# A change to a kernel

A Trainium2 kernel in raw Bass. Each change is traced through the code before it is run; then its result is given, and at the end why.

## The inputs

From the reference program:

~~~python
D_MODEL = 1024
BATCH = 1
SEQ = 512
DEPTH = 2
N_EVEN = (DEPTH + 1) // 2
N_ODD = DEPTH // 2
NORM_EPS = 1e-6
SSD_HEAD_DIM = 64
SSD_HEADS = 16
SSD_GROUPS = 2
SSD_HEADS_PER_GROUP = SSD_HEADS // SSD_GROUPS
SSD_STATE = 128
SSD_CHUNK = 128
CONV_WIDTH = 4
D_SSM = SSD_HEADS * SSD_HEAD_DIM
CONV_DIM = D_SSM + 2 * SSD_GROUPS * SSD_STATE
GLA_HEADS = 4
GLA_KEY_DIM = D_MODEL // 2
GLA_VAL_DIM = D_MODEL
GLA_HEAD_K = GLA_KEY_DIM // GLA_HEADS
GLA_HEAD_V = GLA_VAL_DIM // GLA_HEADS
GLA_GATE_RANK = 16
GLA_GATE_NORM = 16.0
GLA_CHUNK = 64
IN_SIZES = (D_SSM, CONV_DIM, SSD_HEADS, GLA_KEY_DIM, GLA_KEY_DIM, GLA_VAL_DIM, GLA_VAL_DIM, GLA_GATE_RANK)
IN_COLS = sum(IN_SIZES)
MIX_WIDTH = D_SSM + GLA_VAL_DIM
MLA_HEADS = 16
MLA_NOPE = 64
MLA_ROPE = 32
MLA_V = 64
MLA_Q_RANK = 384
MLA_KV_RANK = 256
ROPE_THETA = 10000.0
ATTN_BLOCK = 128
FFN_HIDDEN = -(-(8 * D_MODEL) // (3 * 256)) * 256
DEPTH_2 = 1
HG_HEADS = 8
HG_DK = 128
HG_DV = 128
HG_CHUNK = 64
RET_HEADS = 4
def setup_inputs(seed=0):
    out = dict(first_inputs(seed))
    for name, value in second_inputs(seed + 1).items():
        if name != "x":
            out[name + "_2"] = value
    return out
def setup_inputs(seed=0):
    import zlib
    import numpy as np
    out = dict(_drawn_inputs(seed))
    spreads = {}
    factors = {'ssd_norm': 2.933,
     'gla_norm': 3.985,
     'mix_norm_odd': 5.926,
     'q_lora_norm': 8.0,
     'kv_lora_norm': 6.973,
     'q_nope_norm': 8.0,
     'q_rope_norm': 8.0,
     'k_nope_norm': 8.0,
     'k_rope_norm': 8.0,
     'norm_mix_w_2': 3.226,
     'hg_norm_w_2': 24.043,
     'norm_ffn_w_2': 27.424,
     'final_norm_w_2': 7.752}
    for name, (base, spread) in spreads.items():
        noise = np.random.default_rng([zlib.crc32(name.encode()), seed]).standard_normal(out[name].shape)
        drawn = base * np.exp(spread * noise) if base else spread * noise
        out[name] = jnp.asarray(drawn.astype(out[name].dtype))
    for name, factor in factors.items():
        out[name] = (out[name] * factor).astype(out[name].dtype)
    return out
~~~

## The kernel

This version passes the check below. Parts that the changes do not touch are left out, as marked.

~~~python
import math
from contextlib import ExitStack, nullcontext
import numpy as np
import concourse.bass as bass
from concourse import mybir
F32 = mybir.dt.float32
F32R = mybir.dt.float32r
I32 = mybir.dt.int32
U32 = mybir.dt.uint32
ALU = mybir.AluOpType
ACT = mybir.ActivationFunctionType
AX = mybir.AxisListType
P = 128
T = 512
D = 1024
DT = D // P
# ... lines 17 to 21 left out
PARTS = 4096
LOG_AND_EXP = "natural_log_exp_and_others"
SLOT = PARTS // 2
class Tally:
    def __init__(self, nc, ctx, name):
        self.sem = ctx.enter_context(nc.semaphore(name))
        self.base = 0
    def at(self, n):
        return self.base + n
    def close(self, n):
        self.base += n
class Chain:
    def __init__(self, tally, engine):
        self.tally, self.engine, self.n = tally, engine, 0
# ... lines 36 to 39 left out
    def close(self):
        self.tally.close(self.n)
# ... lines 42 to 54 left out
    for name, top, low in (("q_sum_even", 1.5, 3.0), ("q_sum_odd", 3.0, 1.5)):
        out[name] = np.where(s[None, :] < 64, top, low).astype(f) * out["ones64"]
    keep = np.ones((P, T), f)
# ... lines 58 to 65 left out
    scale = f(96.0 ** -0.5)
# ... lines 67 to 87 left out
    return np.concatenate(m, axis=1).astype(np.int32)
# ... lines 89 to 108 left out
        self.ring = self.sb(ctx, "ring", [P, PARTS])
        self.w_hi = self.sb(ctx, "w_hi", [P, PARTS], F32R)
        self.w_lo = self.sb(ctx, "w_lo", [P, PARTS], F32R)
        self.cols = self.sb(ctx, "cols_sb", [P, COL_W])
        self.basic = self.sb(ctx, "basic", [P, 3 * P])
        self.eps = self.sb(ctx, "eps", [P, 1])
# ... lines 115 to 119 left out
        self.ps = ctx.enter_context(nc.psum_tensor("ps", [P, 8, T], F32))
        def tally(name):
            return Tally(nc, ctx, name)
        self.loaded = tally("loaded")
        self.slot0_loaded = tally("slot0_loaded")
        self.slot1_loaded = tally("slot1_loaded")
        self.mm_done = tally("mm_done")
        self.bank_free = tally("bank_free")
# ... lines 128 to 130 left out
        self.piece_free = tally("piece_free")
        self.hi_done = tally("hi_done")
        self.lo_done = tally("lo_done")
# ... lines 134 to 136 left out
        self.summed = tally("summed")
# ... lines 138 to 158 left out
        self.g_ready = tally("g_ready")
# ... lines 160 to 170 left out
    def tally(self, name):
        self.n_tallies += 1
        return self.spent.pop() if self.spent else Tally(self.nc, self.ctx, f"{name}_{self.n_tallies}")
    def spend(self, n, *tallies):
        for t in tallies:
            t.close(n)
        self.spent += tallies
# ... lines 178 to 180 left out
        at, n = CONST_AT[name]
# ... lines 182 to 184 left out
    at = CONST_AT["ident"][0]
# ... lines 186 to 240 left out
def occupy(c, pe, bank, n):
    for _ in range(n):
        pe.matmul(c.ps[:, bank, 0:3 * P], c.ident, c.basic[:, 0:3 * P], start=True, stop=True)
# ... lines 244 to 246 left out
    act.activation(rs, rs, ACT.Ln, bias=c.eps[:], scale=1.0 / width).then_inc(c.log_done.sem, 1)
    act.wait_ge(c.log_done.sem, c.log_done.at(1))
    act.activation(rs, rs, ACT.Exp, scale=-0.5).then_inc(c.rstd_done.sem, 1)
# ... lines 250 to 263 left out
    def high(self, act, k):
        c = self.c
        act.activation(c.h_hi[:, k, :], c.xT[:, k, :], ACT.Copy, scale=self.weight(k)).then_inc(c.input_high.sem, 1)
    def low(self, dve, k):
        c = self.c
        dve.wait_ge(c.input_high.sem, c.input_high.at(k + 1))
        dve.scalar_tensor_tensor(c.h_lo[:, k, :], c.xT[:, k, :], self.weight(k), c.h_hi[:, k, :].bitcast(F32),
                                 ALU.mult, ALU.subtract).then_inc(c.input_low.sem, 1)
# ... lines 272 to 294 left out
        act.activation(rs, rs, ACT.Ln, bias=c.eps[:], scale=1.0 / D).then_inc(c.log_done.sem, 1)
# ... lines 296 to 319 left out
    at = slice(SLOT, SLOT + width)
# ... lines 321 to 324 left out
    at = slice(SLOT, SLOT + width)
# ... lines 326 to 332 left out
        self.hi, self.lo = halves or ((lambda k: c.h_hi[:, k, :]), (lambda k: c.h_lo[:, k, :]))
        self.whole = whole if whole is not None else c.sb(ctx, "whole", [P, 4, T])
        self.made, self.high, self.low, self.odd_low = c.normal_made, c.normal_high, c.normal_low, c.normal_odd_low
    def close(self):
        self.made.close(DT)
        self.high.close(DT)
        self.low.close(DT - len(self.BY_POOL))
        self.odd_low.close(len(self.BY_POOL))
# ... lines 341 to 368 left out
        def low(k):
            dve.wait_ge(self.high.sem, self.high.at(k + 1))
            dve.tensor_tensor(self.lo(k), self.whole[:, k % 4, :], self.hi(k).bitcast(F32), ALU.subtract
                              ).then_inc(self.low.sem, 1)
# ... lines 373 to 390 left out
def first_pieces(w):
    return [w[m, :, :] for m in range(min(2, w.shape[0]))]
def halves(w):
    return [w[0, :, 0:D], w[0, :, D:2 * D]]
def first_pieces_tokens(w):
    return [w[0, :, 0:2 * T], w[0, :, 2 * T:4 * T] if w.shape[2] > 2 * T else w[1, :, 0:2 * T]]
def start_pieces(c, block, then, more=None):
    then = then or []
# ... lines 399 to 402 left out
        for s, piece in enumerate(then):
# ... lines 404 to 409 left out
        for s, piece in enumerate(then):
# ... lines 411 to 417 left out
    for s, piece in enumerate(then or []):
        at = slice(s * SLOT, s * SLOT + piece.shape[1])
# ... lines 420 to 422 left out
    pe.matmul(out, w_hi, x_hi, start=start, stop=False)
    pe.matmul(out, w_hi, x_lo, start=False, stop=False)
    return pe.matmul(out, w_lo, x_hi, start=False, stop=stop)
def low_last(c, pe, out, w_hi, w_lo, x_hi, x_lo, n, start, stop, low):
    for k in range(n):
        at = slice(k * P, (k + 1) * P)
# ... lines 429 to 432 left out
        mm = pe.matmul(out, w_lo[:, k * P:(k + 1) * P], x_hi(k), start=False, stop=stop and k == n - 1)
    return mm
def linear(c, w, kt, nb, hi, lo, dst, add=False, src=None, then=None, beside=None, root_of=None, normal=None,
# ... lines 436 to 443 left out
def linear_block(c, ctx, w, kt, nb, hi, lo, dst, add, src, then, beside, root_of, normal, more, extra=(), rest=0,
# ... lines 445 to 455 left out
    scaled, turned = scaled or takes, True
# ... lines 457 to 481 left out
    with opened(c, run) as block:
# ... lines 483 to 566 left out
        def _(pool):
# ... lines 568 to 596 left out
            def low_then(s):
                nw = then[s].shape[1]
                pool.wait_ge(c.hi_done.sem, c.hi_done.at(1 + s + total))
                pool.tensor_tensor(half(c.w_lo, s, nw), raw(s, nw), half(c.w_hi, s, nw).bitcast(F32), ALU.subtract
                                   ).then_inc(c.lo_done.sem, 1)
# ... lines 602 to 707 left out
    c.piece_free.close(-ahead)
    c.bank_free.close(nb + 2 if (tail or tokens_next) and not makes else nb)
def arrived(engine, loaded, m, s):
    engine.wait_ge(loaded[s].sem, loaded[s].at(16 - 8 * s) + m * 8)
def close_pieces(c, total, tail=True):
    c.slot0_loaded.close(16 * ((total + 1) // 2))
    c.slot1_loaded.close(16 * (total // 2))
# ... lines 715 to 721 stand in the diff
    total = nb * np_
    (loads, halved), c.started = c.started, (0, 0)
    steps = beside[1] if beside else []
    each = -(-len(steps) // total)
    flip = 0 if head else 1
    assert not steps or nb == 2
# ... lines 728 to 737 left out
    with opened(c, run) as block:
# ... lines 739 to 757 left out
        def _(pool):
            if not loads:
                pool.sem_inc(c.lo_done.sem, 2)
            def one(i, r, q, m, s):
                at = slice(s * SLOT, s * SLOT + wd)
                pool.wait_ge(c.hi_done.sem, c.hi_done.at(1) + m)
# ... lines 764 to 767 left out
        def _(pe):
            if head:
                pe.sem_inc(c.piece_free.sem, 2)
            def one(i, r, q, m, s, first=False):
                pe.wait_ge(c.lo_done.sem, c.lo_done.at(3) + m)
                for t in range(NCH):
                    if q == 0 and not first:
                        pe.wait_ge(c.bank_free.sem, c.bank_free.at(1 + t) + i * NCH)
                    tt = slice(t * P, (t + 1) * P)
                    for k in range(2):
                        at = slice(s * SLOT + k * T, s * SLOT + (k + 1) * T)
# ... lines 779 to 784 stand in the diff
            pieces(one, pe.Fori, 0 if head else 2 * np_)
            pe.wait_ge(c.bank_free.sem, c.bank_free.at(1 + nb * NCH))
            occupy(c, pe, 4 * flip, 3)
        @block.vector
        def _(dve):
            dve.sem_inc(c.bank_free.sem, 2 * NCH)
# ... lines 791 to 793 left out
            def one(i, r, q, m, s):
                if q < np_ - 1:
                    return
                dve.wait_ge(c.piece_free.sem, c.piece_free.at(3) + m)
                for t in range(NCH):
                    dve.tensor_scalar(dst[:, t, bass.ds(i * T, T)], c.ps[:, 4 * (r ^ flip) + t, :], c.rT[:, t:t + 1], None, ALU.mult
                                      ).then_inc(c.bank_free.sem, 1)
# ... lines 801 to 810 left out
class Beside:
    PARTS = 12
    def __init__(self, c, w, nb, hi, lo, dst, banks, then):
        self.c, self.w, self.nb, self.hi, self.lo, self.dst, self.banks, self.then = c, w, nb, hi, lo, dst, banks, then
        self.loaded = (c.slot0_loaded, c.slot1_loaded)
        self.scaled, self.curved = c.tally("tile_scaled"), c.tally("tile_silu")
        self.part = 0
    def close(self):
        c = self.c
        c.spend(self.nb, self.scaled, self.curved)
        close_pieces(c, self.nb)
        c.bank_free.close(self.nb + 2)
        c.started = (2, 1)
# ... lines 824 to 826 left out
        c, nb = self.c, self.nb
# ... lines 828 to 830 left out
        for s, piece in enumerate(self.then):
            sp.wait_ge(c.lo_done.sem, c.lo_done.at(nb + 1 + s))
            sp.dma_start(self.slot(c.ring, s), piece).then_inc(self.loaded[s].sem, 16)
    def high(self, act, m):
        c = self.c
        arrived(act, self.loaded, m, m % 2)
        act.wait_ge(c.piece_free.sem, c.piece_free.at(1 + m))
        act.copy(self.slot(c.w_hi, m), self.slot(c.ring, m)).then_inc(c.hi_done.sem, 1)
    def low(self, pool, m):
        c = self.c
        pool.wait_ge(c.hi_done.sem, c.hi_done.at(1 + m))
        pool.tensor_tensor(self.slot(c.w_lo, m), self.slot(c.ring, m), self.slot(c.w_hi, m).bitcast(F32), ALU.subtract
                           ).then_inc(c.lo_done.sem, 1)
    def low_then(self, pool):
        c = self.c
        pool.wait_ge(c.lo_done.sem, c.lo_done.at(2 + self.nb))
        pool.sem_inc(c.lo_done.sem, 2)
        self.low(pool, self.nb)
    def products(self, pe, parts):
# ... lines 850 to 868 left out
    def keep(self, act, m):
        c = self.c
        act.wait_ge(c.piece_free.sem, c.piece_free.at(3 + m))
        act.copy(self.dst(m), c.ps[:, self.banks[m % 2], :]).then_inc(c.bank_free.sem, 1)
        if m + 2 < self.nb:
            self.high(act, m + 2)
    def scale(self, pool, m):
        c = self.c
        pool.wait_ge(c.bank_free.sem, c.bank_free.at(3 + m))
        pool.tensor_tensor(self.dst(m), self.dst(m), c.r[:], ALU.mult).then_inc(self.scaled.sem, 1)
        if m + 2 < self.nb:
            self.low(pool, m + 2)
    def silu(self, act, m):
        act.wait_ge(self.scaled.sem, self.scaled.at(m + 1))
        act.activation(self.dst(m), self.dst(m), ACT.Silu).then_inc(self.curved.sem, 1)
# ... lines 884 to 888 left out
        self.summed, self.made, self.done = c.tally("conv_sum"), c.tally("conv_made"), c.tally("conv_silu")
# ... lines 890 to 921 left out
    def close(self):
        self.c.spend(3 * CONVT, self.summed)
        self.c.spend(CONVT, self.made, self.done)
NH, NG = 16, 2
CARRY = NCH - 1
OFF = [0, 512, 896, 1152]
WID = 1280
class StateSpace:
# ... lines 930 to 937 left out
        tally = c.tally
# ... lines 939 to 947 left out
    def rows(self, ctx):
# ... lines 949 to 953 left out
        self.keep = c.sb(ctx, "keep", [NH, T])
# ... lines 955 to 969 left out
            sp.dma_start(self.keep[:], c.const("keep")[0:NH, :]).then_inc(self.keep_loaded.sem, 16)
# ... lines 971 to 1049 left out
def ssd(c, z, xbc, state, then):
# ... lines 1051 to 1054 left out
    with ExitStack() as ctx:
        tally = c.tally
# ... lines 1057 to 1059 left out
        S = c.sb(ctx, "state", [P, NG, CARRY, T])
        cb_made, cb_kept, b_turned, b_kept = tally("cb_made"), tally("cb_kept"), tally("b_turned"), tally("b_kept")
        x_turned, x_kept, left_made = tally("ssd_x_turned"), tally("ssd_x_kept"), tally("left_made")
        weights_made, s_summed, s_decayed, s_made = (
            tally("ssd_weights"), tally("s_summed"), tally("s_decayed"), tally("s_made"))
        inside, outside, carried_in, skipped, added, gated, z_made = (
# ... lines 1066 to 1249 left out
def silu_steps(c, x, n):
    return [lambda act, k=k: act.activation(x[:, k, :], x[:, k, :], ACT.Silu).then_inc(c.g_ready.sem, 1)
            for k in range(n)] + [lambda act: act.wait_ge(c.g_ready.sem, c.g_ready.at(n))]
# ... lines 1253 to 1259 left out
def forget_attention(c, q, k, F, v, out, roots, gate, masks, masks_loaded, fill):
    nc = c.nc
    H, LV, MASKED = 8, 7, 5
    BASE = (2, 6)
    with ExitStack() as ctx:
# ... lines 1265 to 1267 left out
        kendT = c.sb(ctx, "kendT", [P, 2, CARRY * P])
        S = c.sb(ctx, "S", [P, 2, CARRY, P])
        sq = c.sb(ctx, "sq", [P, 2, T])
        tally = c.tally
        zeroed, diag_done, q_made, level_done, region_done = (
            tally("zeroed"), tally("diag_done"), tally("q_made"), tally("level_done"), tally("region_done"))
        moved, grown, kept, base_kept = tally("moved"), tally("grown"), tally("kept"), tally("base_kept")
        turned, turn_kept, s_summed, s_made = tally("turned"), tally("turn_kept"), tally("s_summed"), tally("s_made")
        summed, o_squared, o_free, o_summed, sum_kept, o_log, o_rstd, gated = (
            tally("summed"), tally("o_squared"), tally("o_free"), tally("o_summed"), tally("sum_kept"), tally("o_log"), tally("o_rstd"),
            tally("gated"))
# ... lines 1279 to 1286 left out
        def products(h, w):
            if w == 1:
                return F(h)
            if w == P:
                return dec[:, h, :]
            at = T - 2 * T // w
            return G[:, h % 2, at:at + T // w]
        def cut(t, j):
            return t[:, j * P:(j + 1) * P]
        FILL = ((3, 3, 2, 3, 2, 3, 2, 3, 2, 3, 2, 3, 2, 3), (2, 2, 2, 1, 2, 2, 1, 2, 2, 1, 2, 2, 1, 2),
                (2, 2, 2, 1, 2, 2, 1, 2, 2, 1, 2, 2, 1, 2), (2, 1, 2, 1, 2, 1, 2, 1, 0, 0, 0, 0, 0, 0))
        with nc.Block() as block:
# ... lines 1299 to 1302 left out
            def _(pe):
# ... lines 1304 to 1309 left out
                def scores(h, l):
# ... lines 1311 to 1323 left out
                    for b in range(T // (2 * w)):
                        left, right = slice(2 * w * b, 2 * w * b + w), slice(2 * w * b + w, 2 * w * (b + 1))
                        rows = slice(2 * w * b % P, 2 * w * b % P + w)
# ... lines 1327 to 1336 left out
                def states(h):
# ... lines 1338 to 1391 left out
            def _(act):
# ... lines 1393 to 1403 left out
                def keep_sum(h):
                    act.wait_ge(o_summed.sem, o_summed.at(h + 1))
                    act.copy(k(h), c.ps[:, 7, :]).then_inc(sum_kept.sem, 1)
                def head_log(h, n):
                    act.wait_ge(sum_kept.sem, sum_kept.at(h + n))
                    act.activation(roots(h, n), roots(h, n), ACT.Ln, bias=c.eps[:], scale=1.0 / P).then_inc(o_log.sem, n)
                def head_root(h, n):
                    act.wait_ge(o_log.sem, o_log.at(h + n))
                    act.activation(roots(h, n), roots(h, n), ACT.Exp, scale=-0.5).then_inc(o_rstd.sem, n)
# ... lines 1413 to 1448 left out
            def _(dve):
# ... lines 1450 to 1472 left out
                def keep(h, l):
# ... lines 1474 to 1488 left out
                def states(h):
# ... lines 1490 to 1492 left out
                    for j in range(CARRY):
                        n = CARRY * h + j
                        bank = cut(c.ps[:, 7, :], j)
# ... lines 1496 to 1551 left out
class Decayed:
    def __init__(self, c, ctx, early, q, k, B):
        self.c, self.q, self.k, self.B = c, q, k, B
        self.across = c.sb(ctx, "k_across", [P, 4, T // 2])
# ... lines 1556 to 1561 left out
        tally = c.tally
# ... lines 1563 to 1598 left out
    def carry(self, dve):
# ... lines 1600 to 1611 left out
    def steps(self):
        def exps(h):
            def step(act):
# ... lines 1615 to 1617 left out
                act.activation(self.E[:, h % 2, 1, :], self.E[:, h % 2, 0, :], ACT.Exp).then_inc(self.grown.sem, 1)
                act.wait_ge(self.grown.sem, self.grown.at(h + 1))
                act.activation(self.E[:, h % 2, 0, :], self.E[:, h % 2, 0, :], ACT.Exp, scale=-1.0).then_inc(self.shrunk.sem, 1)
            return step
        def gains(act):
            act.wait_ge(self.gains_left.sem, self.gains_left.at(2))
            act.activation(self.gain[:, 0, :, :], self.gain[:, 0, :, :], ACT.Exp).then_inc(self.gains.sem, 1)
            act.activation(self.gain[:, 1, :, 0:4], self.gain[:, 1, :, 0:4], ACT.Exp).then_inc(self.gains.sem, 1)
            act.activation(self.gain[:, 2, :, :], self.middles(), ACT.Exp).then_inc(self.gains.sem, 1)
            ends = self.B[:].rearrange("p h (j w) -> p h j w", w=P)[:, :, :, P - 1]
            act.activation(self.dec[:], ends, ACT.Exp).then_inc(self.gains.sem, 1)
        return [exps(0), exps(1), gains, exps(2), exps(3)]
    def close(self):
        self.c.spend(4, self.spread, self.grown, self.shrunk, self.gains)
# ... lines 1632 to 1638 stand in the diff
        kendT = c.sb(ctx, "kendT", [P, 2, T])
        S = c.sb(ctx, "S", [P, 2, 3, W])
        sq = c.sb(ctx, "sq", [P, 2, T])
# ... lines 1642 to 1669 stand in the diff
                        pe.wait_ge(turn_kept.sem, turn_kept.at(h))
# ... lines 1671 to 1684 stand in the diff
                    if h:
                        pe.wait_ge(o_free.sem, o_free.at(2 * h))
                    for y in range(2):
                        for j in range(NCH):
                            o = cut(c.ps[:, 5 + y, :], j)
                            mm = pe.matmul(o, v(j)[:, h * W + y * P:h * W + (y + 1) * P], cut(x.A[:, h % 2, :], j),
                                           start=True, stop=j == 0)
                            if j:
                                mm = pe.matmul(o, S[:, h % 2, j - 1, y * P:(y + 1) * P], cut(x.qbegin(h), j),
                                               start=False, stop=True)
# ... lines 1695 to 1716 stand in the diff
                def keep_turn(h):
                    act.wait_ge(turned.sem, turned.at(h + 1))
                    if h >= 2:
                        act.wait_ge(s_summed.sem, s_summed.at(CARRY * (h - 1)))
                    act.copy(kendT[:, h % 2, 0:CARRY * P], c.ps[:, 2, 0:CARRY * P]).then_inc(turn_kept.sem, 1)
                def outputs(h):
                    act.wait_ge(summed.sem, summed.at(h + 1))
                    if h:
                        act.wait_ge(o_summed.sem, o_summed.at(h))
                    for y in range(2):
# ... lines 1727 to 1772 stand in the diff
                                                     ALU.mult, ALU.add).then_inc(s_made.sem, 1)
                        else:
                            dve.tensor_copy(S[:, h % 2, 0, :], bank).then_inc(s_made.sem, 1)
                keep(0)
                for h in range(H):
                    if h + 1 < H:
                        keep(h + 1)
                    states(h)
# ... lines 1781 to 1799 stand in the diff
        self.keep = c.sb(ctx, "keep", [P, T])
        self.curve = c.sb(ctx, "curve", [P, 4, T])
        self.low = c.sb(ctx, "gk_low", [P, 4, T])
        self.w2 = c.sb(ctx, "w2s", [48, T])
        self.keep_loaded, self.w2_loaded = c.tally("keep_loaded"), c.tally("w2_loaded")
        self.summed, self.magnitude, self.exponential = c.tally("gk_summed"), c.tally("gk_abs"), c.tally("gk_exp")
        self.curved, self.lowest, self.left, self.scaled, self.made = (
# ... lines 1807 to 1809 left out
    def close(self):
        self.c.spend(16, self.keep_loaded, self.w2_loaded)
        self.c.spend(4, self.summed, self.magnitude, self.exponential, self.curved, self.lowest, self.left, self.scaled,
                     self.made)
    def tensor(self, pe, i):
        c = self.c
        if i == 1:
            pe.wait_ge(self.w2_loaded.sem, self.w2_loaded.at(16))
            for m in range(4):
                pe.matmul(c.ps[:, 2 + m, :], self.w2[32:48, m * P:(m + 1) * P], self.small[32:48, :],
                          start=True, stop=True).then_inc(self.summed.sem, 1)
    def scalar(self, act, m):
# ... lines 1822 to 1824 left out
        if 3 <= m < 7:
            k = m - 3
            act.wait_ge(self.summed.sem, self.summed.at(k + 1))
            act.activation(curve[:, k, :], c.ps[:, 2 + k, :], ACT.Abs, bias=c.col("gla_gk_b", k)).then_inc(self.magnitude.sem, 1)
            act.wait_ge(self.magnitude.sem, self.magnitude.at(k + 1))
            act.activation(curve[:, k, :], curve[:, k, :], ACT.Exp, scale=-1.0).then_inc(self.exponential.sem, 1)
            act.wait_ge(self.exponential.sem, self.exponential.at(k + 1))
# ... lines 1832 to 1839 stand in the diff
            dve.wait_ge(self.lowest.sem, self.lowest.at(k + 1))
            dve.wait_ge(self.curved.sem, self.curved.at(k + 1))
            dve.tensor_tensor(low[:, k, :], low[:, k, :], self.curve[:, k, :], ALU.subtract).then_inc(self.left.sem, 1)
            dve.wait_ge(self.left.sem, self.left.at(k + 1))
# ... lines 1844 to 1850 left out
def even_layer(c, joint):
    d = c.dram
    hh, hl = (lambda k: c.h_hi[:, k, :]), (lambda k: c.h_lo[:, k, :])
    with ExitStack() as outer:
        low_rank = c.sb(outer, "low_rank", [P, 1, T])
        small = low_rank[:, 0, :]
        with ExitStack() as ctx:
            proj = c.sb(ctx, "proj_ssd", [P, 20, T])
# ... lines 1859 to 1883 left out
                    def sync(sp, m):
                        if 2 <= m < FRONT:
                            state.sync(sp, m - 2)
# ... lines 1887 to 1898 left out
            with ExitStack() as inner:
                hi = c.sb(inner, "part_hi", [P, DT, T], F32R)
                lo = c.sb(inner, "part_lo", [P, DT, T], F32R)
                linear(c, d["w_out_even"], DT, DT, lambda t: hi[:, t, :], lambda t: lo[:, t, :], c.xT, add=True,
                       normal=lambda t: c.col("ssd_norm", t), then=first_pieces(d["w_gla"]),
                       ends=(lambda t: y[:, t, :], lambda t: c.ps[:, 6 + t // 4, :]), run=block, tail=False)
        with ExitStack() as ctx:
            proj = c.sb(ctx, "proj_gla", [P, 16, T])
            v = c.sb(ctx, "v", [P, NCH, D])
# ... lines 1908 to 1927 stand in the diff
            block = joint.enter_context(c.nc.Block())
            linear(c, d["w_out_even2"], DT, DT, lambda t: hi[:, t, :], lambda t: lo[:, t, :], c.xT, add=True,
                   normal=lambda t: c.col("gla_norm", t % 2), ends=(lambda t: x.moved[:, t, :], lambda t: k[:, t // 2, :]),
# ... lines 1931 to 1934 left out
def swiglu(c, layer, then, x_in, run, weight, ahead):
    d = c.dram
    hh, hl = (lambda k: c.h_hi[:, k, :]), (lambda k: c.h_lo[:, k, :])
# ... lines 1938 to 1941 left out
    with ExitStack() as ctx:
        hid_hi = c.sb(ctx, f"hid_hi{layer}", [P, HT, T], F32R)
        hid_lo = c.sb(ctx, f"hid_lo{layer}", [P, HT, T], F32R)
        with ExitStack() as inner:
            gate = c.sb(inner, f"gate{layer}", [P, 2, T])
            up = c.sb(inner, f"up{layer}", [P, 2, T])
            loaded = (c.slot0_loaded, c.slot1_loaded)
            with nullcontext(run) as block:
# ... lines 1950 to 1961 left out
                def _(act):
                    def high(i, r):
                        for u in range(2):
                            at = slice((2 * u + r) * D, (2 * u + r + 1) * D)
                            act.wait_ge(loaded[u].sem, loaded[u].at(16) + i * 16)
                            act.wait_ge(c.piece_free.sem, c.piece_free.at(1 + u) + i * 2)
                            act.copy(c.w_hi[:, at], c.ring[:, u * SLOT:u * SLOT + D]).then_inc(c.hi_done.sem, 1)
                    def silu(i, r):
                        act.wait_ge(c.c_ready.sem, c.c_ready.at(1) + i)
                        act.activation(gate[:, r, :], gate[:, r, :], ACT.Silu).then_inc(c.act_done.sem, 1)
# ... lines 1972 to 1991 left out
                    def low(p, m):
                            u, at = m % 2, slice((2 * (m % 2) + m // 2) * D, (2 * (m % 2) + m // 2 + 1) * D)
                            pool.wait_ge(c.hi_done.sem, c.hi_done.at(1 + m) + p * 4)
                            pool.tensor_tensor(c.w_lo[:, at], c.ring[:, u * SLOT:u * SLOT + D], c.w_hi[:, at].bitcast(F32),
                                               ALU.subtract).then_inc(c.lo_done.sem, 1)
# ... lines 1997 to 2009 left out
                def _(pe):
# ... lines 2011 to 2014 left out
                    def piece(p, m):
# ... lines 2016 to 2078 left out
def latent_attention(c, then, q, oq, x_in, run):
    nc, d = c.nc, c.dram
    hh, hl = (lambda k: c.h_hi[:, k, :]), (lambda k: c.h_lo[:, k, :])
# ... lines 2082 to 2087 left out
    with ExitStack() as ctx:
        tally = c.tally
        mats_loaded, trig_loaded = tally("mats_loaded"), tally("trig_loaded")
        made, kept, tiles_read = tally("made"), tally("kept"), tally("tiles_read")
# ... lines 2092 to 2100 left out
        scored, masked, max_made, exp_done = tally("scored"), tally("masked"), tally("max_made"), tally("exp_done")
        turned, turn_kept, weighed = tally("turned"), tally("turn_kept"), tally("weighed")
# ... lines 2103 to 2145 left out
                def low(p):
                    at = slice(p % 2 * SLOT, p % 2 * SLOT + pieces[p].shape[1])
                    pool.wait_ge(c.hi_done.sem, c.hi_done.at(p + 1))
                    pool.tensor_tensor(c.w_lo[:, at], c.ring[:, at], c.w_hi[:, at].bitcast(F32), ALU.subtract
                                       ).then_inc(c.lo_done.sem, 1)
# ... lines 2151 to 2341 left out
                def high(p, s, width):
                    at = slice(s * SLOT, s * SLOT + width)
                    act.copy(c.w_hi[:, at], c.ring[:, at]).then_inc(c.hi_done.sem, 1)
# ... lines 2345 to 2462 left out
                def keep(x, dst, bank):
                    dve.wait_ge(made.sem, made.at(x + 1))
                    dve.tensor_copy(dst, c.ps[:, bank, :]).then_inc(kept.sem, 1)
# ... lines 2466 to 2604 left out
        run = joint.pop_all()
        run.close()
        x_out = Input(c, ctx, lambda k: c.col("ffn_norm1", k))
        block = joint.enter_context(c.nc.Block())
# ... lines 2609 to 2647 left out
        self.by_sin, self.by_cos, self.turned = c.tally("by_sin"), c.tally("by_cos"), c.tally("turned")
# ... lines 2649 to 2670 left out
    def close(self):
        self.c.spend(32, self.trig_loaded)
        self.c.spend(64, self.decay_loaded)
        self.c.spend(16, self.by_sin, self.by_cos, self.turned)
# ... lines 2675 to 2726 left out
        self.c, self.o, self.g, self.hi, self.lo = c, o, g, hi, lo
        self.sums, self.sq, self.whole = sums, room[:, 0:4, :], room[:, 4:8, :]
        self.silu, self.squared, self.added = c.tally("silu"), c.tally("squared"), c.tally("added")
        self.gated, self.summed, self.log, self.rstd = c.tally("gated"), c.tally("summed"), c.tally("log"), c.tally("rstd")
# ... lines 2731 to 2746 left out
    def gate(self, act, t):
        act.wait_ge(self.c.bank_free.sem, self.c.bank_free.at(t + 3))
        act.activation(self.g(t), self.g(t), ACT.Silu).then_inc(self.silu.sem, 1)
    def high(self, act, t):
        act.wait_ge(self.made.sem, self.made.at(t + 1))
        act.copy(self.hi(t), self.whole[:, t % 4, :]).then_inc(self.high_made.sem, 1)
# ... lines 2753 to 2795 left out
    def low(self, dve, t):
        dve.wait_ge(self.high_made.sem, self.high_made.at(t + 1))
        dve.tensor_tensor(self.lo(t), self.whole[:, t % 4, :], self.hi(t).bitcast(F32), ALU.subtract
                          ).then_inc(self.low_made.sem, 1)
# ... lines 2800 to 2813 left out
    def close(self):
        self.c.spend(16, self.silu, self.squared, self.gated, self.made, self.high_made, self.low_made)
        self.c.spend(12, self.added)
        self.c.spend(4, self.summed, self.log, self.rstd)
class Merge:
    def __init__(self, c, a, b, gate, hi, lo):
        self.c, self.a, self.b, self.gate, self.hi, self.lo = c, a, b, gate, hi, lo
        self.sigmoid, self.weighted, self.joined = c.tally("sigmoid"), c.tally("weighted"), c.tally("joined")
        self.high_made, self.low_made = c.tally("merged_high"), c.tally("merged_low")
    def high(self, act, k):
        act.wait_ge(self.joined.sem, self.joined.at(k + 1))
        act.copy(self.hi(k), self.a(k)).then_inc(self.high_made.sem, 1)
# ... lines 2826 to 2835 left out
    def low(self, dve, k):
        dve.wait_ge(self.high_made.sem, self.high_made.at(k + 1))
        dve.tensor_tensor(self.lo(k), self.a(k), self.hi(k).bitcast(F32), ALU.subtract).then_inc(self.low_made.sem, 1)
# ... lines 2839 to 2853 left out
    def close(self):
        self.c.spend(16, self.sigmoid, self.weighted)
        self.c.spend(8, self.joined, self.high_made, self.low_made)
def mix2(c, x_in, block, joint):
    d = c.dram
    hh, hl = (lambda k: c.h_hi[:, k, :]), (lambda k: c.h_lo[:, k, :])
    with ExitStack() as outer:
        y_hg = c.sb(outer, "y_hg", [P, DT, T])
        v = y_hg[:].rearrange("p (j a) t -> p j (a t)", j=NCH)
        with ExitStack() as ctx:
# ... lines 2864 to 2869 left out
            with ExitStack() as inner:
                F = c.sb(inner, "forget", [P, 8, T])
# ... lines 2872 to 2936 left out
        ch, tally = self.ch, self.ch.tally
# ... lines 2938 to 2954 left out
HALF = 64
DENSE = T - P
HALVES = DENSE // HALF
# ... lines 2958 to 2974 left out
def peer_stream(c, hh, hl, out):
    nc, d = c.nc, c.dram
    w = d["w_peer_q"]
    with ExitStack() as ctx:
        tally = c.tally
# ... lines 2980 to 3045 left out
        rows = c.xT[:].rearrange("p (r s) t -> p r (s t)", r=4)
# ... lines 3047 to 3056 left out
        with nc.Block() as block:
# ... lines 3058 to 3080 left out
                    sp.dma_start(d["gates"][:, h, at, :], stage[:, h % 2, at, :]).then_inc(gate_stored[h % 2].sem, 16)
# ... lines 3082 to 3148 left out
                def high(m, i):
                    act.wait_ge(loaded[i].sem, loaded[i].at(16 - 4 * i) + m * 4)
                    act.wait_ge(c.mm_done.sem, c.mm_done.at(1) + m)
                    act.copy(at_slot(c.w_hi, i), at_slot(c.ring, i)).then_inc(c.hi_done.sem, 1)
# ... lines 3153 to 3274 left out
                def low(m, i):
                    pool.wait_ge(c.hi_done.sem, c.hi_done.at(1) + m)
                    pool.tensor_tensor(at_slot(c.w_lo, i), at_slot(c.ring, i), at_slot(c.w_hi, i).bitcast(F32), ALU.subtract
                                       ).then_inc(c.lo_done.sem, 1)
# ... lines 3279 to 3312 left out
            def _(pe):
# ... lines 3314 to 3354 left out
                def gates(g):
# ... lines 3356 to 3528 left out
                def low(n, i):
                    dve.wait_ge(weight_hi_done.sem, weight_hi_done.at(1) + n)
                    dve.tensor_tensor(weight_lo[:, i, :], act_in[:, i, :], weight_hi[:, i, :].bitcast(F32), ALU.subtract
                                      ).then_inc(weight_lo_done.sem, 1)
# ... lines 3533 to 3569 left out
                def close(t):
                    dve.wait_ge(y_rstd.sem, y_rstd.at(t + 1))
                    for half in (slice(0, T), slice(T, D)):
                        dve.scalar_tensor_tensor(x_tok[:, t, half], x_tok[:, t, half], y_rs[:, t:t + 1], final_w[:, half],
                                                 ALU.mult, ALU.mult).then_inc(out_made.sem, 1)
# ... lines 3575 to 3593 left out
def peer(c, out):
    hh, hl = (lambda k: c.h_hi[:, k, :]), (lambda k: c.h_lo[:, k, :])
# ... lines 3596 to 3600 left out
        x_in, block = even_layer(c, joint)
        x_in = swiglu(c, 0, [dram["w_dqkv"][0], dram["w_dqkv"][1]], x_in, block, lambda k: c.col("mix_norm_odd", k), 0)
        x_in, block = mla(c, x_in, block, joint)
# ... lines 3604 to 3606 left out
def tiles_of(w):
    k, n = w.shape
    return np.ascontiguousarray(w.reshape(k // P, P, n // P, P).transpose(2, 1, 0, 3)).reshape(n // P, P, k)
# ... lines 3610 to 3613 left out
    return v.reshape(-1, P).T
def layout(i):
    out = {}
    out["x"] = i["x"][0].T.reshape(DT, P, T).transpose(1, 0, 2)
# ... lines 3618 to 3624 stand in the diff
    out["w_out_even2"] = tiles_of(i["w_out_even"][0][D:2 * D])
    gu = [[tiles_of(i[n][l]) for n in ("w_gate", "w_up")] for l in range(2)]
    out["w_gate_up"] = np.stack([np.concatenate(p, axis=2) for p in gu])
    for l in range(2):
        out[f"w_down{l}"] = tiles_of(i["w_down"][l])
# ... lines 3630 to 3685 left out
def kernel(**inputs):
# ... lines 3687 to 3690 left out
    dram = {k[3:]: nc.dram_tensor(k, v.shape, mybir.dt.from_np(v.dtype), kind="ExternalInput").ap()
            for k, v in arrays.items()}
    dram["acum"] = nc.dram_tensor("acum", [16, T], F32, kind="Internal").ap()
    dram["gates"] = nc.dram_tensor("gates", [P, HALVES, P, HALF], F32, kind="Internal").ap()
    dram["acts"] = nc.dram_tensor("acts", [NB, P, DENSE], F32, kind="Internal").ap()
    dram["xs"] = nc.dram_tensor("xs", [P, NCH, D], F32, kind="Internal").ap()
# ... lines 3697 to 3701 left out
~~~

## The check

Each version is built for the chip and then run in the instruction-level simulator with its race detector on. The run must end, and the outputs must be finite and agree with the reference within bounds. A version can fail by a data race, a semaphore race, a deadlock, NaN or inf, wrong values, a read of memory that it has not written, or a refusal by the build. The simulator fills memory that was never written with NaN and refuses most reads of bytes that still belong to an earlier tile.

## Change 1, to the kernel above

~~~diff
--- before.py
+++ after.py
@@ -715,7 +715,7 @@
     c.hi_done.close(total)
     c.lo_done.close(total + 2 if tail else total)
     c.piece_free.close(total + 2 if tail else total)
-def linear_tokens(c, w, kt, nb, hi, lo, dst, beside=None, run=None, head=True):
+def linear_tokens(c, w, kt, nb, hi, lo, dst, beside=None, run=None, head=True, banks_after=()):
     np_ = kt // 2
     wd = 2 * T
     loaded = (c.slot0_loaded, c.slot1_loaded)
@@ -779,6 +779,8 @@
                         mm = passes(pe, c.ps[:, 4 * (r ^ flip) + t, :], hi(2 * q + k)[:, tt], lo(2 * q + k)[:, tt],
                                     c.w_hi[:, at], c.w_lo[:, at], q == 0 and k == 0, q == np_ - 1 and k == 1)
                 mm.then_inc(c.piece_free.sem, 1)
+            for read, n in banks_after:
+                pe.wait_ge(read.sem, read.at(n))
             if not head:
                 for m in range(2 * np_):
                     one(m // np_, m // np_, m % np_, m, m % 2, first=m < np_)
@@ -1632,7 +1634,7 @@
         self.c.spend(2, self.gains_left, self.zeroed)
         self.c.spend(8, self.decayed)
         self.c.spend(12, self.carried)
-def direct_attention(c, x, v, out, gate, then):
+def direct_attention(c, x, v, out, gate, roots, fill):
     nc = c.nc
     H, W = 4, 2 * P
     with ExitStack() as ctx:
@@ -1642,28 +1644,27 @@
         tally = c.tally
         scored, kept, turned, turn_kept = tally("scored"), tally("kept"), tally("turned"), tally("turn_kept")
         s_summed, s_made, summed, o_free = tally("s_summed"), tally("s_made"), tally("summed"), tally("o_free")
-        o_squared, o_summed, o_log, o_rstd, gated = (
-            tally("o_squared"), tally("o_summed"), tally("o_log"), tally("o_rstd"), tally("gated"))
+        o_squared, o_summed, sum_kept, o_log, o_rstd, gated = (
+            tally("o_squared"), tally("o_summed"), tally("sum_kept"), tally("o_log"), tally("o_rstd"), tally("gated"))
+        FILL = ((6, 3, 5, 0), (4, 2, 8, 4), (4, 2, 4, 4), (0, 5, 0, 7))
         with nc.Block() as block:
             @block.sync
             def _(sp):
-                for s, piece in enumerate(then):
-                    sp.dma_start(c.ring[:, s * SLOT:s * SLOT + D], piece
-                                 ).then_inc((c.slot0_loaded, c.slot1_loaded)[s].sem, 16)
+                fill.sync(sp)
             @block.tensor
             def _(pe):
                 def cut(t, j):
                     return t[:, j * P:(j + 1) * P]
                 def scores(h):
-                    if h >= 2:
-                        pe.wait_ge(kept.sem, kept.at(2 * (h - 1)))
+                    if h:
+                        pe.wait_ge(kept.sem, kept.at(2 * h))
                     q, k = x.q(h), x.k(h)
                     for n in range(8):
                         rows, at = slice(64 * (n % 2), 64 * (n % 2) + 64), slice(64 * n, 64 * n + 64)
-                        pe.matmul(c.ps[rows, h % 2, at], k[:, at], q[:, at], start=True, stop=True)
+                        pe.matmul(c.ps[rows, 0, at], k[:, at], q[:, at], start=True, stop=True)
                     for j in range(NCH):
                         at = slice(j * P + 64, (j + 1) * P)
-                        mm = pe.matmul(c.ps[0:64, h % 2, at], x.across[:, h, 64 * j:64 * j + 64], q[:, at], start=True, stop=True)
+                        mm = pe.matmul(c.ps[0:64, 0, at], x.across[:, h, 64 * j:64 * j + 64], q[:, at], start=True, stop=True)
                     mm.then_inc(scored.sem, 1)
                 def turn(h):
                     if h:
@@ -1671,14 +1672,15 @@
                     for j in range(CARRY):
                         mm = pe.transpose(cut(c.ps[:, 2, :], j), cut(x.kend(h), j), c.ident)
                     mm.then_inc(turned.sem, 1)
-                def states(h):
+                def states(h, parts):
                     pe.wait_ge(turn_kept.sem, turn_kept.at(h + 1))
                     for j in range(CARRY):
                         n = CARRY * h + j
-                        if n >= 2:
-                            pe.wait_ge(s_made.sem, s_made.at(n - 1))
-                        pe.matmul(c.ps[:, 3 + n % 2, 0:W], cut(kendT[:, h % 2, :], j), v(j)[:, h * W:(h + 1) * W],
+                        if n:
+                            pe.wait_ge(s_made.sem, s_made.at(n))
+                        pe.matmul(c.ps[:, 3, 0:W], cut(kendT[:, h % 2, :], j), v(j)[:, h * W:(h + 1) * W],
                                   start=True, stop=True).then_inc(s_summed.sem, 1)
+                        fill.products(pe, parts)
                 def outputs(h):
                     pe.wait_ge(kept.sem, kept.at(2 * h + 2))
                     pe.wait_ge(s_made.sem, s_made.at(CARRY * (h + 1)))
@@ -1695,22 +1697,27 @@
                     mm.then_inc(summed.sem, 1)
                 def sum_squares(h):
                     if h:
-                        pe.wait_ge(o_log.sem, o_log.at(h))
+                        pe.wait_ge(sum_kept.sem, sum_kept.at(h))
                     for y in range(2):
                         pe.wait_ge(o_squared.sem, o_squared.at(2 * h + y + 1))
                         mm = pe.matmul(c.ps[:, 7, :], c.ones, sq[:, y, :], start=y == 0, stop=y == 1)
                     mm.then_inc(o_summed.sem, 1)
+                pe.sem_inc(c.piece_free.sem, 2)
                 scores(0)
                 turn(0)
                 for h in range(H):
+                    beside_scores, beside_states, beside_outputs, beside_sums = FILL[h]
                     if h + 1 < H:
                         scores(h + 1)
+                        fill.products(pe, beside_scores)
                         turn(h + 1)
-                    states(h)
+                        fill.products(pe, beside_scores)
+                    states(h, beside_states)
                     outputs(h)
+                    fill.products(pe, beside_outputs)
                     if h:
                         sum_squares(h - 1)
-                occupy(c, pe, 3, 4)
+                        fill.products(pe, beside_sums)
                 sum_squares(H - 1)
             @block.scalar
             def _(act):
@@ -1727,46 +1734,74 @@
                         act.activation(sq[:, y, :], c.ps[:, 5 + y, :], ACT.Square).then_inc(o_squared.sem, 1)
                     for y in range(2):
                         act.copy(out(2 * h + y), c.ps[:, 5 + y, :]).then_inc(o_free.sem, 1)
-                def head_root(h):
+                def keep_sum(h):
                     act.wait_ge(o_summed.sem, o_summed.at(h + 1))
-                    act.activation(x.k(h), c.ps[:, 7, :], ACT.Ln, bias=c.eps[:], scale=1.0 / W).then_inc(o_log.sem, 1)
-                    act.wait_ge(o_log.sem, o_log.at(h + 1))
-                    act.activation(x.k(h), x.k(h), ACT.Exp, scale=-0.5).then_inc(o_rstd.sem, 1)
+                    act.copy(x.k(h), c.ps[:, 7, :]).then_inc(sum_kept.sem, 1)
+                def head_log(h, n):
+                    act.wait_ge(sum_kept.sem, sum_kept.at(h + n))
+                    act.activation(roots(h, n), roots(h, n), ACT.Ln, bias=c.eps[:], scale=1.0 / W).then_inc(o_log.sem, n)
+                def head_root(h, n):
+                    act.wait_ge(o_log.sem, o_log.at(h + n))
+                    act.activation(roots(h, n), roots(h, n), ACT.Exp, scale=-0.5).then_inc(o_rstd.sem, n)
                 keep_turn(0)
+                act.preload_act_table(ACT.Silu)
+                fill.high(act, 0)
+                fill.high(act, 1)
                 keep_turn(1)
-                act.wait_ge(c.slot0_loaded.sem, c.slot0_loaded.at(16))
-                act.copy(c.w_hi[:, 0:D], c.ring[:, 0:D]).then_inc(c.hi_done.sem, 1)
+                fill.keep(act, 0)
+                fill.silu(act, 0)
+                fill.keep(act, 1)
                 outputs(0)
+                fill.silu(act, 1)
                 keep_turn(2)
+                fill.keep(act, 2)
+                fill.silu(act, 2)
+                fill.keep(act, 3)
+                keep_sum(0)
                 outputs(1)
-                head_root(0)
+                fill.silu(act, 3)
                 keep_turn(3)
+                fill.keep(act, 4)
+                fill.silu(act, 4)
+                keep_sum(1)
                 outputs(2)
-                head_root(1)
+                fill.keep(act, 5)
+                fill.silu(act, 5)
+                fill.keep(act, 6)
+                keep_sum(2)
                 outputs(3)
-                head_root(2)
-                head_root(3)
+                fill.silu(act, 6)
+                fill.keep(act, 7)
+                fill.silu(act, 7)
+                act.preload_act_table_set(LOG_AND_EXP)
+                head_log(0, H - 1)
+                keep_sum(H - 1)
+                fill.high(act, fill.nb)
+                head_log(H - 1, 1)
+                head_root(0, H)
                 act.wait_ge(o_rstd.sem, o_rstd.at(H))
             @block.vector
             def _(dve):
+                dve.sem_inc(c.bank_free.sem, 2)
                 def keep(h):
                     dve.wait_ge(scored.sem, scored.at(h + 1))
                     if h >= 2:
                         dve.wait_ge(summed.sem, summed.at(h - 1))
                     chunks = lambda t, rows: t[rows, h % 2, :].rearrange("p (j t) -> p j t", t=P)
+                    scored_bank = lambda rows: c.ps[rows, 0, :].rearrange("p (j t) -> p j t", t=P)
                     up, down = slice(0, 64), slice(64, P)
                     dve.copy_predicated(chunks(x.A, up), x.later[up, :].unsqueeze(1).broadcast_to([64, NCH, P]),
-                                        chunks(c.ps, up)).then_inc(kept.sem, 1)
+                                        scored_bank(up)).then_inc(kept.sem, 1)
                     dve.copy_predicated(chunks(x.A, down)[:, :, 64:P],
                                         x.later[down, 64:P].unsqueeze(1).broadcast_to([64, NCH, 64]),
-                                        chunks(c.ps, down)[:, :, 64:P]).then_inc(kept.sem, 1)
+                                        scored_bank(down)[:, :, 64:P]).then_inc(kept.sem, 1)
                 def states(h):
                     for j in range(CARRY):
                         n = CARRY * h + j
                         dve.wait_ge(s_summed.sem, s_summed.at(n + 1))
                         if h >= 2 and j == 0:
                             dve.wait_ge(summed.sem, summed.at(h - 1))
-                        bank = c.ps[:, 3 + n % 2, 0:W]
+                        bank = c.ps[:, 3, 0:W]
                         if j:
                             dve.wait_ge(s_made.sem, s_made.at(n))
                             dve.scalar_tensor_tensor(S[:, h % 2, j, :], S[:, h % 2, j - 1, :], x.dec[:, h, j:j + 1], bank,
@@ -1781,19 +1816,32 @@
                 dve.wait_ge(s_made.sem, s_made.at(CARRY * H))
             @block.gpsimd
             def _(pool):
+                def gated_tiles(h):
+                    for t in (2 * h, 2 * h + 1):
+                        pool.wait_ge(o_free.sem, o_free.at(t + 1))
+                        pool.wait_ge(fill.curved.sem, fill.curved.at(t + 1))
+                        pool.tensor_tensor(out(t), out(t), gate(t), ALU.mult).then_inc(gated.sem, 1)
                 pool.sem_inc(c.lo_done.sem, 2)
-                pool.wait_ge(c.hi_done.sem, c.hi_done.at(1))
-                pool.tensor_tensor(c.w_lo[:, 0:D], c.ring[:, 0:D], c.w_hi[:, 0:D].bitcast(F32), ALU.subtract
-                                   ).then_inc(c.lo_done.sem, 1)
-                for t in range(2 * H):
-                    pool.wait_ge(o_free.sem, o_free.at(t + 1))
-                    pool.tensor_tensor(out(t), out(t), gate(t), ALU.mult).then_inc(gated.sem, 1)
+                fill.low(pool, 0)
+                fill.low(pool, 1)
+                for m in range(3):
+                    fill.scale(pool, m)
+                gated_tiles(0)
+                fill.scale(pool, 3)
+                fill.scale(pool, 4)
+                gated_tiles(1)
+                fill.scale(pool, 5)
+                gated_tiles(2)
+                fill.scale(pool, 6)
+                fill.scale(pool, 7)
+                fill.low_then(pool)
+                gated_tiles(3)
                 pool.wait_ge(gated.sem, gated.at(2 * H))
     x.close()
-    c.spend(H, scored, turned, turn_kept, summed, o_summed, o_log, o_rstd)
+    c.spend(H, scored, turned, turn_kept, summed, o_summed, sum_kept, o_log, o_rstd)
     c.spend(2 * H, kept, o_free, o_squared, gated)
     c.spend(CARRY * H, s_summed, s_made)
-    c.started = (2, 1)
+    fill.close()
 class GatedGates:
     def __init__(self, c, ctx, small, B):
         self.c, self.small, self.B = c, small, B
@@ -1832,8 +1880,8 @@
             act.activation(curve[:, k, :], curve[:, k, :], ACT.Ln, bias=1.0).then_inc(self.curved.sem, 1)
     def vector(self, dve, i):
         c, low = self.c, self.low
-        if 4 <= i < 8:
-            k = i - 4
+        if 3 <= i < 7:
+            k = i - 3
             dve.wait_ge(self.summed.sem, self.summed.at(k + 1))
             dve.tensor_scalar(low[:, k, :], c.ps[:, 2 + k, :], c.col("gla_gk_b", k), 0.0, ALU.add, ALU.min
                               ).then_inc(self.lowest.sem, 1)
@@ -1908,20 +1956,20 @@
             B = c.sb(ctx, "B_gla", [P, 4, T])
             with ExitStack() as inner:
                 gates = GatedGates(c, inner, small, B)
-                linear(c, d["w_gla"], DT, 16, hh, hl, proj, then=first_pieces_tokens(d["w_v_even"]),
+                linear(c, d["w_gla"], DT, 8, hh, hl, proj, then=first_pieces_tokens(d["w_v_even"]),
                        beside=(gates.vector, gates.scalar), more=(lambda sp, m: None, gates.tensor, None),
                        loads=gates.loads, run=block, head=False, tail=False, tokens_next=True, scaled=True)
-                gates.close()
             q, k, g = proj[:, 0:4, :], proj[:, 4:8, :], proj[:, 8:16, :]
             with ExitStack() as inner:
                 x = Decayed(c, ctx, inner, lambda i: q[:, i, :], lambda i: k[:, i, :], B)
                 linear_tokens(c, d["w_v_even"], DT, 2, hh, hl, v,
-                              beside=(x.vector, x.steps() + silu_steps(c, g, 8) + [log_and_exp], x.carry),
-                              run=block, head=False)
+                              beside=(x.vector, x.steps(), x.carry),
+                              run=block, head=False, banks_after=((gates.magnitude, 4), (gates.lowest, 4)))
+                gates.close()
             run.close()
-            c.g_ready.close(8)
             direct_attention(c, x, lambda j: v[:, j, :], lambda i: x.moved[:, i, :], lambda i: g[:, i, :],
-                             first_pieces(d["w_out_even2"]))
+                             lambda h, n: k[:, h:h + n, :].rearrange("p h t -> p (h t)"),
+                             Beside(c, d["w_gla_g"], 8, hh, hl, lambda m: g[:, m, :], (1, 4), first_pieces(d["w_out_even2"])))
             hi = c.over(proj, "o_hi", [P, DT, T], F32R, 8 * T)
             lo = c.over(v, "o_lo", [P, DT, T], F32R)
             x_in = Input(c, ctx, lambda k: c.col("ffn_norm0", k))
@@ -3618,7 +3666,8 @@
     w = i["w_in_even"][0]
     dt_w, gk_w = w[:, 2560:2576], w[:, 5648:5664]
     out["w_ssd"] = tiles_of(np.concatenate([dt_w, dt_w, gk_w, gk_w] * 2 + [w[:, 1024:2560], w[:, 0:1024]], axis=1))
-    out["w_gla"] = tiles_of(np.concatenate([w[:, 2576:3600], w[:, 4624:5648]], axis=1))
+    out["w_gla"] = tiles_of(w[:, 2576:3600])
+    out["w_gla_g"] = tiles_of(w[:, 4624:5648])
     out["w_v_even"] = wide_tiles_of(w[:, 3600:4624])
     out["gla_gk_w2"] = i["gla_gk_w2"][0]
     out["w_out_even"] = tiles_of(i["w_out_even"][0][0:D])
~~~

### Trace

1. The diff in order.
- `linear_tokens` gains `banks_after`; PE waits on each listed semaphore before its first product.
- `direct_attention`: `then` becomes `roots, fill`. Scores use bank 0 only, states bank 3 only; turns stay in bank 2, outputs in 5 and 6, sums in 7. `sum_kept` and `FILL` are new. PE, ACT and Pool interleave `Beside` work on banks 1 and 4, the ring, `w_hi`/`w_lo`, `hi_done`, `lo_done`, `piece_free` and `bank_free`.
- `GatedGates.vector` runs at i = 3..6 instead of 4..7.
- `even_layer`: `w_gla` shrinks from 16 tiles to 8, `gates.close()` moves after `linear_tokens`, the Silu steps and `g_ready.close(8)` go.
- `layout`: `w_gla` is split into `w_gla` and `w_gla_g`.

2. `banks_after`. With `head=False`, `flip` is 1, so tokens with r = 0 write banks 4..7 and r = 1 writes 0..3. The gate products write `c.ps[:, 2 + m, :]`, banks 2..5. Their readers are ACT's Abs (`magnitude`) and DVE's `tensor_scalar` (`lowest`). Could a token product overwrite bank 4 or 5 first? PE waits `magnitude.at(4)` and `lowest.at(4)`, all four of each, before `one(...)`. Closed for all four banks. The tallies are still unspent then, since `gates.close()` follows, and `Decayed` cannot be handed those semaphores meanwhile.

3. Gate indices. ACT handles k = m-3 at m = 3..6; DVE now handles k at i = 3..6, inside 8 tiles. Can the equal index lock? ACT's gate steps wait on `summed` and on ACT's own counts; DVE waits on `curved`, from ACT. Nothing printed in `scalar` waits on DVE, so no cycle appears. The lines of `linear_block` that place these calls are left out.

4. Freed buffers. `curve` and `low` leave the stack in Python while the block continues. DVE's last gate step waits `curved.at(4)`, after ACT's last write of `curve`, so later DVE writes come after ACT's. ACT's `gains` step waits for DVE. `Decayed`'s allocations are left out; nothing printed breaks here.

5. Steps. `x.steps()` has 5 entries, so `each` falls from 2 to 1: exps(0) and exps(1) at m = 1, then gains, exps(2), exps(3) at m = 2..4. Could the later placement lock DVE? ACT's weight copies depend on loads, which come from SP, and `piece_free`, which comes from PE. PE's bank waits in the second half are `at(5..8)`, met by `dve.sem_inc(c.bank_free.sem, 2 * NCH)` = 8. DVE waiting longer on ACT therefore does not hold ACT's copies. No step now increments `g_ready`, and its close is removed too, so that balances.

6. Fill count. h=0: 2·6+3·3+5 = 26 (its sums entry is skipped by `if h`). h=1: 8+6+8+4 = 26. h=2: 8+6+4+4 = 22. h=3: 15+0+7 = 22, with no scores. The total is 96 = 8·12 (`PARTS = 12`). Tiles finish at parts 12, 24, ..., 96; the last during the final `beside_sums`.

7. First trips, head 0. PE increments `piece_free` to 2, then scores(0), turn(0). ACT: keep_turn(0), high(0), high(1). Pool: `lo_done` 2, then 3 and 4. scores(1) waits `kept` 2, from DVE keep(0). Six parts, turn(1) (needs `turn_kept` 1), six parts: tile 0 ends, `piece_free` 3. ACT keep(0) makes `bank_free` 3 and runs high(2); Pool scale(0) then low(2), `lo_done` 5; silu(0) gets `scaled` 1. states(0) waits `s_made` 1 and 2, which DVE gives. outputs(0), five parts to 26: tile 1 ends at 24, and keep(1) gets `piece_free` 4. The body of `products` is left out; consistent needs for tile m are `lo_done` 3+m and `bank_free` 1+m, and tile 2 finds 5 and 3.

8. Middle, heads 1 and 2. scores(2) waits `kept` 4; turn(2) `turn_kept` 2; parts reach 34. ACT before keep(2) needs `summed` 1, `scaled` 2, `turned` 3 and `s_summed` 3, all issued. The first state of head 1 takes parts to 36: tile 2 ends. ACT keep(2), silu(2) (Pool's third `scale`), then keep(3) needs part 48, reached after outputs(1), whose `o_free` 2 came from ACT outputs(0). keep_sum(0) has `o_summed` 1; outputs(1) follows. Pool gated_tiles(0) needs `curved` 2, given. keep_turn(3) needs turn(3), which needs `kept` 6 and `turn_kept` 3. Tile 4 ends at 60, before keep(4). keep_sum(1) needs sum_squares(1), whose `sum_kept` 1 is given; the parts before it use tile 5, with low(5) done in scale(3). No cycle.

9. Last, head 3. Tile 5 ends at 72 in sums of h=2; keep(5) and high(7) follow, Pool scale(5) makes low(7). States of head 3 reach 79, 84, 89: tile 6 ends at 84, and tile 7 has `lo_done` 10. keep_sum(2) needs sum_squares(2), issued after outputs(3) (`o_free` 6, from outputs(2)). Then seven parts end tile 7, and sum_squares(3) waits `sum_kept` 3 and `o_squared` 8, both reached by ACT before silu(6). keep(7) needs `piece_free` 10, issued before sum_squares(3). head_log(0, 3), keep_sum(3), high(8), head_log(3, 1), head_root(0, 4): `o_log` 3+1 = 4. Pool low_then waits `lo_done` 10, adds 2, and low(8) gets `hi_done` 9. gated_tiles(3) has `curved` 8. It drains.

10. Closing counts. high(8) waits slot 0 at 16+64 = 80, its fifth load. `close_pieces(c, 8)` takes 64 per slot, `hi_done` 8, `lo_done` 10, `piece_free` 10. Left over: `hi_done` 1, `lo_done` 13-10 = 3, `piece_free` 0, as the removed code left them. `bank_free` 2+8 less 10 is 0. `c.started = (2, 1)` is kept. `scaled`, `curved` and `sum_kept` total 8, 8 and 4, as spent.

11. Single banks and slots. Bank 0: scores(h) waits `kept.at(2 * h)`, both halves of head h-1. Bank 3: matmul n waits `s_made.at(n)`. Bank 7: `sum_kept.at(h)`. `kendT` reuse waits `s_summed` 3(h-1). Banks 1 and 4 belong to the fill alone. The PSUM page makes two engines on one bank and quadrant a collision; every reuse above has a completion wait.

12. Data. `w_gla_g` is columns 4624:5648, the second half of the old concatenation, so values agree. `g` is proj tiles 8..15; keep writes, scale multiplies by `c.r`, silu follows, and Pool's product waits `curved.at(t + 1)`. `roots(h, n)` is `k[:, h:h+n, :]`; keep_sum writes `x.k(h)`, the same tile by `lambda i: k[:, i, :]` and the later `ends`. `o_hi` over `proj` at 8·T lands on `g` only after this block. Is `c.h_hi` still intact for the fill? No printed line rewrites it between; `Decayed`'s placement is left out.

13. Weighing. Counts, banks and cross-engine order all close. The riskiest access is the token products into banks 4 and 5 while gate logits are read, closed by `pe.wait_ge(read.sem, read.at(n))`. Residual doubt lies in unseen lines of `linear_block` and `Decayed`. The forecast is a pass.

Verdict before the run: it passes the check (chance of passing: 82 in 100).

### Result

The version failed with a data race.

~~~text
PsumBankConflict: PSUM bank conflict (core 0): DVE READ(ps) and the earlier Activation READ(ps) both use PSUM bank 2, partitions 0-31, and nothing orders them: the earlier instruction is Activation instruction #105 and engine DVE is only synchronized with Activation instructions through #104.
Prior Instruction I-1908 : ACT Activation wait:S[below_21]>=5 out=[dt.float32@curve_36_set:[[2048, 128], [1, 512]]] in=[dt.float32@ps_set+1024:[[4096, 128], [1, 512]], dt.float32@cols_sb_7_set+86:[[173, 128], [1, 1]], 1, 0] func=ActivationFunctionType.Abs  update:S[between_20]++1
Current Instruction I-2205 : DVE TensorScalarPtr wait:S[below_21]>=5 out=[dt.float32@gk_low_37_set:[[2048, 128], [1, 512]]] in=[dt.float32@ps_set+1024:[[4096, 128], [1, 512]], dt.float32@cols_sb_7_set+86:[[173, 128], [1, 1]], 0] op0=AluOpType.add reverse0=False op1=AluOpType.min reverse1=False apply_transpose=False is_tensor_scalar_addr=False is_scalar_tensor_tensor=False is_tensor_tensor_scan=False negate_second_output=False  update:S[turns_kept_17]++1
~~~

## Trying a fix

Both numbered reads are gate step k = 0. I-1908 is ACT's Abs into `curve`, the unordered Activation #105; I-2205 is DVE's `tensor_scalar` into `low`. Both read `c.ps[:, 2 + k, :]`, bank 2, and both wait only for `S[below_21]>=5`, which is `summed`. That wait orders each after PE, not after the other, and two reading engines still collide. DVE is synchronised through #104 only. The change moved `vector` from `4 <= i < 8` to `3 <= i < 7`, the index of ACT's own step; the lost tile's wait likely ordered them. The same pair meets on banks 3, 4 and 5. DVE must wait for `magnitude` k + 1 before reading. Moving the index back would put the gates' last step outside the 8 tiles.

~~~diff
--- before.py
+++ after.py
@@ -1884,4 +1884,5 @@
             k = i - 3
             dve.wait_ge(self.summed.sem, self.summed.at(k + 1))
+            dve.wait_ge(self.magnitude.sem, self.magnitude.at(k + 1))
             dve.tensor_scalar(low[:, k, :], c.ps[:, 2 + k, :], c.col("gla_gk_b", k), 0.0, ALU.add, ALU.min
                               ).then_inc(self.lowest.sem, 1)
~~~

`magnitude` is incremented by the Abs itself on completion, so each DVE read follows ACT's read of the same bank, for all four k. No new cycle appears: the same `vector` step already waits `curved.at(k + 1)`, a later result of the same ACT step. No count changes, and `magnitude` is spent only after `linear_tokens`. The remaining risk is a hidden fault: buffers freed by the gates and reused by `Decayed`, or the long fill schedule. Chance of passing: 77 in 100.

The patched version passed the check.

The run confirms the cause and the check found no second fault; it was not run on a chip. The patch cures the fault and keeps the whole change, giving up the overlap of each Abs with DVE's read of its bank; the `summed` wait it keeps is now implied. The printed lines do not bear out "outside the 8 tiles": the old `4 <= i < 8` ends at i = 7, the last of eight tiles if the calls count from 0, and the lines of `linear_block` that make them are left out.

## Why change 1 failed

The rule that decides is in the Trainium skill's page on PSUM: two engines on one bank and quadrant collide, reads against reads included. By that page a chip that overlapped these two would raise `PSUM_COLLISION`, and the reads would mostly return wrong data. Before the change DVE ran each gate step one tile after ACT's, and a wait in left-out lines likely covered the Abs.

The trace in hindsight. Step 3 stopped short. It visited the moved line, "ACT handles k = m-3 at m = 3..6; DVE now handles k at i = 3..6", but asked only "Can the equal index lock?". It never asked whether the two steps could run together. Step 2 had already named both instructions as readers of banks 2..5, yet guarded them only against the later PE writes.

Step 11 cited the collision rule and applied it only to banks inside `direct_attention`. The gate steps were never checked against it, though the cited page lists ScalarE read with VectorE read among the colliding pairs.

Step 3 did note that DVE waits on `curved`, but that wait stands after the `tensor_scalar`, too late to order its read. Only a wait in left-out lines could have ordered the pair; steps 3 and 13 named `linear_block` as unseen, but not that this order rested on it. Step 13's "cross-engine order all close" was therefore false.

To carry over. When a change moves one engine's step relative to another's, list every PSUM bank and quadrant both touch, reads included, and find the wait, direct or through other engines, that puts one access after the other's completion; a shared wait on the producer orders neither reader against the other.
